# A change to a kernel

A Trainium2 kernel in raw Bass. Each change is traced through the code before it is run; then its result is given, and at the end why.

## The inputs

From the reference program:

~~~python
D_MODEL = 1024
BATCH = 1
SEQ = 256
DEPTH = 4
N_MIXERS = 3
SB_HEADS = 16
SB_HEAD_DIM = D_MODEL // SB_HEADS
SB_BLOCK = 128
SSD_EXPAND = 2
SSD_D_INNER = SSD_EXPAND * D_MODEL
SSD_HEAD_DIM = 64
SSD_HEADS = SSD_D_INNER // SSD_HEAD_DIM
SSD_GROUPS = 8
SSD_HPG = SSD_HEADS // SSD_GROUPS
SSD_STATE = 128
SSD_CONV = 4
SSD_CHUNK = 128
SSD_CONV_DIM = SSD_D_INNER + 2 * SSD_GROUPS * SSD_STATE
SSD_IN_DIM = SSD_D_INNER + SSD_CONV_DIM + SSD_HEADS
SSD_NORM_GROUP = SSD_D_INNER // SSD_GROUPS
SC_WIDTH = 3
D_FF = 2816
RMS_EPS = 1e-6
N_SB_LAYERS = (DEPTH + 2) // 3
N_SSD_LAYERS = (DEPTH + 1) // 3
N_SC_LAYERS = DEPTH // 3
kernel_name = "hybrid_sb_ssd_shortconv_macaron"
_drawn_inputs = setup_inputs
def setup_inputs(seed: int = 0) -> dict:
    key = jax.random.key(seed)
    ks = jax.random.split(key, 24)
    f32 = jnp.float32
    def wn(k, shape, fan_in):
        return jax.random.normal(k, shape, f32) * (fan_in ** -0.5)
    def gain(k, shape):
        return 1.0 + 0.01 * jax.random.normal(k, shape, f32)
    dt0 = jnp.exp(jax.random.uniform(ks[14], (N_SSD_LAYERS, SSD_HEADS), f32)
                  * (np.log(0.1) - np.log(0.001)) + np.log(0.001))
    dt_bias = dt0 + jnp.log(-jnp.expm1(-dt0))
    return {
        "x": jax.random.normal(ks[0], (BATCH, SEQ, D_MODEL), f32),
        "ffn1_norm": gain(ks[1], (DEPTH, D_MODEL)),
        "ffn1_w_gu": wn(ks[2], (DEPTH, D_MODEL, 2 * D_FF), D_MODEL),
        "ffn1_w_down": wn(ks[3], (DEPTH, D_FF, D_MODEL), D_FF),
        "mix_norm": gain(ks[4], (DEPTH, D_MODEL)),
        "ffn2_norm": gain(ks[5], (DEPTH, D_MODEL)),
        "ffn2_w_gu": wn(ks[6], (DEPTH, D_MODEL, 2 * D_FF), D_MODEL),
        "ffn2_w_down": wn(ks[7], (DEPTH, D_FF, D_MODEL), D_FF),
        "sb_w_qkv": wn(ks[8], (N_SB_LAYERS, D_MODEL, 3 * D_MODEL), D_MODEL),
        "sb_w_o": wn(ks[9], (N_SB_LAYERS, D_MODEL, D_MODEL), D_MODEL),
        "ssd_w_in": wn(ks[10], (N_SSD_LAYERS, D_MODEL, SSD_IN_DIM), D_MODEL),
        "ssd_conv_w": wn(ks[11], (N_SSD_LAYERS, SSD_CONV, SSD_CONV_DIM), SSD_CONV),
        "ssd_conv_b": 0.01 * jax.random.normal(ks[12], (N_SSD_LAYERS, SSD_CONV_DIM), f32),
        "ssd_dt_bias": dt_bias,
        "ssd_a_log": jnp.log(jax.random.uniform(ks[15], (N_SSD_LAYERS, SSD_HEADS), f32, 1.0, 16.0)),
        "ssd_d": gain(ks[16], (N_SSD_LAYERS, SSD_HEADS)),
        "ssd_norm": gain(ks[17], (N_SSD_LAYERS, SSD_D_INNER)),
        "ssd_w_out": wn(ks[18], (N_SSD_LAYERS, SSD_D_INNER, D_MODEL), SSD_D_INNER),
        "sc_w_in": wn(ks[19], (N_SC_LAYERS, D_MODEL, 3 * D_MODEL), D_MODEL),
        "sc_conv_w": wn(ks[20], (N_SC_LAYERS, SC_WIDTH, D_MODEL), SC_WIDTH),
        "sc_w_out": wn(ks[21], (N_SC_LAYERS, D_MODEL, D_MODEL), D_MODEL),
        "final_norm": gain(ks[22], (D_MODEL,)),
    }
def setup_inputs(seed=0):
    import zlib
    import numpy as np
    out = dict(_drawn_inputs(seed))
    spreads = {}
    factors = {'ffn1_norm': 5.483,
     'mix_norm': 2.973,
     'ffn2_norm': 7.427,
     'ssd_conv_b': 26.811,
     'ssd_d': 64.0,
     'ssd_norm': 56.256,
     'final_norm': 31.819}
    for name, (base, spread) in spreads.items():
        noise = np.random.default_rng([zlib.crc32(name.encode()), seed]).standard_normal(out[name].shape)
        drawn = base * np.exp(spread * noise) if base else spread * noise
        out[name] = __import__('jax').numpy.asarray(drawn.astype(out[name].dtype))
    for name, factor in factors.items():
        out[name] = (out[name] * factor).astype(out[name].dtype)
    return out
~~~

## The kernel

This version passes the check below. Parts that the changes do not touch are left out, as marked.

~~~python
from contextlib import ExitStack
import concourse.bass as bass
from concourse import mybir
F32 = mybir.dt.float32
F32R = mybir.dt.float32r
ACT = mybir.ActivationFunctionType
ALU = mybir.AluOpType
P = 128
SEQ, D, DFF = 256, 1024, 2816
HALVES = SEQ // P
KD = D // P
NB = D // 512
QUARTERS = NB * HALVES
EPS = 1e-6
# ... lines 15 to 63 left out
PHASES = [("ffn", 0, 0), ("attention", 0, 0), ("ffn", 0, 1),
# ... lines 65 to 68 left out
def build_trunk(nc, x, ffn1_norm, ffn1_w_gu, ffn1_w_down, mix_norm, ffn2_norm, ffn2_w_gu,
# ... lines 70 to 77 left out
    n_phases = len(PHASES)
# ... lines 79 to 83 left out
        return before(p, attention=1, ssd=1, conv=1)
    def raw_base(p):
        return before(p, ssd=3 * SSD_G, conv=2 * KD)
    def chan_base(p):
        return before(p, ssd=4 * SSD_G, conv=KD)
    def tap_base(p):
        return before(p, ssd=3 * 4 * SSD_G, conv=SC_W * KD)
# ... lines 91 to 93 left out
        return before(p, conv=KD)
    def mt_base(p):
        return before(p, attention=KD, ssd=SSD_G, conv=KD)
    def mtp_base(p):
        return before(p, attention=KD, ssd=SSD_G)
# ... lines 99 to 141 left out
    def block_columns(n):
        p = max(q for q in range(n_phases) if base[q] <= n)
# ... lines 144 to 186 left out
    with ctx:
# ... lines 188 to 190 left out
        def sem(name):
            return ctx.enter_context(nc.semaphore(name))
# ... lines 193 to 195 left out
        x_res = sb("x_res", [P, HALVES, D])
# ... lines 197 to 209 left out
        ss = sb("ss", [P, QUARTERS])
        ms = sb("ms", [P, 4])
        rstd = sb("rstd", [P, 2])
        half_rstd = sb("half_rstd", [P, 2])
        rstd_diag = sb("rstd_diag", [P, HALVES, P])
        rstd_row = sb("rstd_row", [P, SEQ])
        neg_half = sb("neg_half", [P, 2])
# ... lines 217 to 228 left out
        xg = area(QUARTERS * 512, True).rearrange("p (i c) -> p i c", i=QUARTERS)
        xn = area(HALVES * D).rearrange("p (h c) -> p h c", h=HALVES)
        squares = area(QUARTERS * 512).rearrange("p (i c) -> p i c", i=QUARTERS)
# ... lines 232 to 240 left out
        v_sb = area(HALVES * 2 * D, True).rearrange("p (h c) -> p h c", h=HALVES)
# ... lines 242 to 251 left out
        z_sb = area(HALVES * SSD_INNER).rearrange("p (h c) -> p h c", h=HALVES)
# ... lines 253 to 271 left out
        acum = sb("acum", [P, CH])
        neg_lower_r = sb("neg_lower_r", [P, P], F32R)
        neg_ones_r = sb("neg_ones_r", [P, P], F32R)
        ident_r = sb("ident_r", [P, P], F32R)
        bar_r = sb("bar_r", [P, P], F32R)
        sp_hi, sp_lo = (m[:, KD:KD + 5, :].rearrange("p k t -> p (k t)")[:, 0:3 * 384].rearrange("p (b c) -> p b c", b=3)
                        for m in (mt_hi, mt_lo))
        dta_hi = sb("dta_hi", [P, CH], F32R)
        dta_lo = sb("dta_lo", [P, CH], F32R)
        upper_r = sb("upper_r", [P, P], F32R)
        acum_t = sb("acum_t", [CH, P])
        e_off = sb("e_off", [P, SSD_HEADS])
        to_end = sb("to_end", [P, SSD_HEADS])
        yss = sb("yss", [P, 2])
        yms = sb("yms", [P, 4])
        yrstd = sb("yrstd", [P, 2])
        bank = [ctx.enter_context(nc.psum_tensor(f"bank{i}", [P, 512], F32)) for i in range(8)]
        up = bank[4:6]
        tb = bank[6:8]
        z_bank = bank[4:7]
        def o_bank(pair):
            return bank[3] if pair in (1, 3, 5) else bank[7]
        def acc(i):
            return bank[i]
        stage_in = [sem(f"stage_in{i}") for i in range(STAGE_SLOTS)]
        hi_done = sem("hi_done")
        lo_done = sem("lo_done")
        block_used = sem("block_used")
        x_in = [sem(f"x_in{n}") for n in range(NB)]
        norms_in = sem("norms_in")
        par_in = sem("par_in")
        bc_in = sem("bc_in")
        gain_in = sem("gain_in")
        out_done = sem("out_done")
        const_zero = sem("const_zero")
        const_done = sem("const_done")
        par_ps = sem("par_ps")
        par_sb = sem("par_sb")
        acc_ready = sem("acc_ready")
        x_updated = sem("x_updated")
        sq_done = sem("sq_done")
        rms_step = sem("rms_step")
        rstd_done = sem("rstd_done")
        diag_done = sem("diag_done")
        xs_scaled = sem("xs_scaled")
        xs2_hi_done = sem("xs2_hi_done")
        xs2_lo_done = sem("xs2_lo_done")
# ... lines 319 to 325 stand in the diff
        xt_lo_done = sem("xt_lo_done")
        half_done = sem("half_done")
        x_summed = sem("x_summed")
        a2_in = sem("a2_in")
        a3_in = sem("a3_in")
        xs_hi_done = sem("xs_hi_done")
        xs_lo_done = sem("xs_lo_done")
        w_summed = sem("w_summed")
        part_copied = sem("part_copied")
        part_summed = sem("part_summed")
        silu_done = sem("silu_done")
        gated = sem("gated")
        ht_ps = sem("ht_ps")
        ht_hi_done = sem("ht_hi_done")
        ht_lo_done = sem("ht_lo_done")
        mt_ps = sem("mt_ps")
        mt_src = sem("mt_src")
        mt_hi_done = sem("mt_hi_done")
        mt_lo_done = sem("mt_lo_done")
        squared_done = sem("squared_done")
        u_normed = sem("u_normed")
        dta_split = sem("dta_split")
        dt_copied, dt_turned = sem("dt_copied"), sem("dt_turned")
        xd_done = sem("xd_done")
        z_silu = sem("z_silu")
        v_ps, v_done = sem("v_ps"), sem("v_done")
        qk_ps, qk_done = sem("qk_ps"), sem("qk_done")
        z_ps, abs_done, exp_done, ln_done = sem("z_ps"), sem("abs_done"), sem("exp_done"), sem("ln_done")
        sp_ready, sp_hi_done, sp_done = sem("sp_ready"), sem("sp_hi_done"), sem("sp_done")
        const_rounded = sem("const_rounded")
        padded = sem("padded")
        cum_ps, log_att_done, att_done = sem("cum_ps"), sem("log_att_done"), sem("att_done")
        dt_act, dt_dve = sem("dt_act"), sem("dt_dve")
        cum2_ps, seg_done, decay_done = sem("cum2_ps"), sem("seg_done"), sem("decay_done")
        acum_t_done, seg_out = sem("acum_t_done"), sem("seg_out")
        seg_in = [sem(f"seg_in{q}") for q in range(4)]
        zz_ps, zz_done = sem("zz_ps"), sem("zz_done")
        raw_ps, tap_first, tap_done, chan_done = sem("raw_ps"), sem("tap_first"), sem("tap_done"), sem("chan_done")
        tok_ps, tok_act, tok_dve = sem("tok_ps"), sem("tok_act"), sem("tok_dve")
        xdt_done = sem("xdt_done")
        wdec_done, hp_ps, hp_done, y_ps = sem("wdec_done"), sem("hp_ps"), sem("hp_done"), sem("y_ps")
        y_step, y_act, y_pool, y_rstd, y_done = sem("y_step"), sem("y_act"), sem("y_pool"), sem("y_rstd"), sem("y_done")
        block = ctx.enter_context(nc.Block())
        def hidden_at(u):
            return 4 * (u % 2)
        def sum_pair(i):
            return tuple(t[:, 2 * KD - 8 + 2 * i:2 * KD - 6 + 2 * i, :].rearrange("p a t -> p (a t)")
                         .rearrange("p (k t) -> p k t", k=4) for t in (mt_hi, mt_lo))
        gain_of = {("ffn", 0): 0, ("ffn", 1): 2 * 4 * KD}
        def down_order(p):
            return (0, 2, 1, 3) if p == n_phases - 1 else (0, 1, 2, 3)
# ... lines 377 to 386 left out
        def entry_pair(p, k):
            if p < n_phases and PHASES[p][0] == "ssd":
# ... lines 389 to 406 left out
        def _(sp):
# ... lines 408 to 419 left out
            after_ssd = 1 + max(q for q in range(n_phases) if PHASES[q][0] == "ssd")
# ... lines 421 to 445 left out
                          .then_inc(done, 16)
                    return
                kh, half = {"G0": (0, 0), "G1": (1, 0), "U0": (0, 1), "U1": (1, 1),
                            "B11": (0, 1), "B12": (0, 0), "B21": (1, 1), "B22": (1, 0)}[name]
                sp.dma_start(to, rows(w_gu[layer], 512 * kh, 4, DFF * half + unit_col(u), 512)).then_inc(done, 16)
            load_norm(0, ffn1_norm, norms_in)
            load_x(0)
            load(0)
            load_x(1)
            load(1)
            load_mixer_vectors()
            for m in range(2, len(loads)):
                load(m)
            sp.dma_start(final_gain, final_norm.rearrange("(a d) -> a d", a=1).to_broadcast([P, D])).then_inc(gain_in, 16)
            def store(i):
                h, cols = i % 2, slice(512 * (i // 2), 512 * (i // 2 + 1))
                sp.dma_start(out[0, h * P:(h + 1) * P, cols], xn[:, h, cols]).then_inc(out_done, 16)
            for count, i in enumerate((0, 2)):
                sp.wait_ge(xn_act, count + 1)
                store(i)
            sp.wait_ge(xn_done, 1)
            store(3)
            sp.wait_ge(out_done, 16 * QUARTERS)
        @block.gpsimd
        def _(pool):
            pool.memset(ident[:, :], 0.0).then_inc(const_zero, 1)
            pool.wait_ge(const_zero, 1)
            pool.affine_select(out=ident[:, :], in_=ident[:, :], compare_op=ALU.not_equal, fill=1.0,
                               base=0, pattern=[[-1, P]], channel_multiplier=1).then_inc(const_done, 1)
            pool.memset(neg_half[:, :], -0.5).then_inc(const_zero, 1)
            pool.memset(ones[:, :], 1.0).then_inc(const_zero, 1)
            pool.memset(upper[:, :], 1.0).then_inc(const_zero, 1)
            pool.memset(neg_lower[:, :], -1.0).then_inc(const_zero, 1)
            pool.memset(neg_ones[:, :], -1.0).then_inc(const_zero, 1)
            pool.memset(bar[:, :], 0.0).then_inc(const_zero, 1)
            pool.wait_ge(const_zero, 7)
            pool.affine_select(out=upper[:, :], in_=upper[:, :], compare_op=ALU.is_ge, fill=0.0,
                               base=0, pattern=[[1, P]], channel_multiplier=-1).then_inc(const_done, 1)
            pool.affine_select(out=neg_lower[:, :], in_=neg_lower[:, :], compare_op=ALU.is_ge, fill=0.0,
                               base=0, pattern=[[-1, P]], channel_multiplier=1).then_inc(const_done, 1)
            pool.affine_select(out=bar[:, :], in_=bar[:, :], compare_op=ALU.is_gt, fill=-1e30,
                               base=0, pattern=[[1, P]], channel_multiplier=-1).then_inc(const_done, 1)
            pool.dma_start(dt_bias_bc[:, :], ssd_dt_bias.to_broadcast([P, SSD_HEADS])).then_inc(bc_in, 16)
            pool.dma_start(a_log_bc[:, :], ssd_a_log.to_broadcast([P, SSD_HEADS])).then_inc(bc_in, 16)
            pool.dma_start(d_bc[:, :], ssd_d.to_broadcast([P, SSD_HEADS])).then_inc(bc_in, 16)
            def root(mean, t, result, step_sem, first, done, scale):
                pool.tensor_scalar(t[:, 2:4], mean, scale, EPS, ALU.mult, ALU.add).then_inc(step_sem, 1)
# ... lines 493 to 505 stand in the diff
                pool.wait_ge(rms_step, 2 * p + 1)
                root(ms[:, 0:2], ms, rstd[:, :], rms_step, 2 * p + 2, rstd_done, 1.0 / D)
                pool.wait_ge(rstd_done, p + 1)
                if PHASES[p][0] == "ffn":
                    pool.tensor_scalar(half_rstd[:, :], rstd[:, :], 0.5, None, ALU.mult).then_inc(half_done, 1)
                    return
                if rows_before(p) >= 1:
                    pool.wait_ge(row_ps, rows_before(p))
                for h in range(HALVES):
                    pool.tensor_scalar(rstd_diag[:, h, :], ident[:, :], rstd[:, h:h + 1], None,
                                       ALU.mult).then_inc(diag_done, 1)
                if PHASES[p][0] == "attention":
                    pool.wait_ge(xt_lo_done, QUARTERS * (p + 1))
                    pool.wait_ge(diag_done, 2 * rows_before(p) + 2)
                    n_pad = 3 * nth("attention", p)
                    pool.memset(k_t.rearrange("p b c e t -> p (b c e t)"), 0.0).then_inc(padded, 1)
                    for h in range(HALVES):
                        pool.wait_ge(padded, n_pad + h + 1)
                        pool.memset(v_sb[:, h, :].rearrange("p (q s) -> p q s", s=256)[:, :, 64:192], 0.0).then_inc(padded, 1)
            def weight_sums(p):
                _, layer, index = PHASES[p]
                w_gu = (ffn1_w_gu, ffn2_w_gu)[index][layer]
                for u in range(N_UNITS):
                    if UNITS[u] != "S":
                        continue
                    b22 = rows(w_gu, 512, 4, unit_col(u), 512)
                    other, to = home[p, u, "B12"][0], home[p, u, "B11"][0]
                    pool.wait_ge(w_summed, 2 * sums_before(nth("ffn", p), u) + SUM_STEP["A1"])
                    pool.dma_start(stage[other][:, :].rearrange("p (k c) -> p k c", k=4), b22,
                                   accum_op=ALU.add).then_inc(a3_in, 16)
                    pool.wait_ge(lo_done, base[p] + FFN_ORDER.index((u, "A1")) + 1)
                    pool.dma_start(stage[to][:, :].rearrange("p (k c) -> p k c", k=4), b22,
                                   accum_op=ALU.add).then_inc(a2_in, 16)
            for p in range(n_phases):
                phase_rstd(p)
                if p < n_phases and PHASES[p][0] == "ffn":
                    weight_sums(p)
                if p < n_phases and PHASES[p][0] == "ssd":
                    def y_root(g):
                        pool.wait_ge(y_act, 2 * (g + 1))
                        root(yss[:, :], yms, yrstd[:, :], y_pool, g + 1, y_rstd, 1.0 / (SSD_INNER // SSD_G))
                    pool.wait_ge(xs2_lo_done, QUARTERS)
                    pool.wait_ge(acum_t_done, 1)
                    pool.dma_start(seg_rows, acum_t[:, :]).then_inc(seg_out, 16)
                    pool.wait_ge(seg_out, 16)
                    for q in range(4):
                        if q >= 1:
                            pool.wait_ge(block_used, base[p] + 4 + q)
                        rows_ = seg_rows[16 * q:16 * (q + 1), :].rearrange("(a h) l -> a (h l)", a=1)
                        pool.dma_start(decay[:, q // 2, 4 * (q % 2):4 * (q % 2 + 1), :, :].rearrange("p g r l -> p (g r l)"),
                                       rows_.to_broadcast([P, 16 * P])).then_inc(seg_in[q], 16)
                    for g in range(SSD_G):
# ... lines 558 to 561 left out
                        for c in range(2):
                            d = decay[:, c, g, :, :]
                            pool.tensor_tensor(d, d, cb[:, c:c + 1, :].to_broadcast([P, SSD_HPG, P]),
# ... lines 565 to 568 left out
        def _(act):
            def split(n):
# ... lines 571 to 573 left out
                p = max(r for r in range(n_phases) if base[r] <= n)
# ... lines 575 to 587 left out
            def entry(p):
                kind = PHASES[p][0] if p < n_phases else None
                def square(i):
# ... lines 591 to 593 left out
                    else:
                        act.wait_ge(x_updated, QUARTERS * (p - 1) + down_order(p - 1).index(i) + 1)
                    act.activation(squares[:, i, :], x_res[:, h, 512 * n:512 * (n + 1)], ACT.Square,
                                   scale=1.0 if kind is not None else D ** -0.5,
                                   accum_out=ss[:, i:i + 1]).then_inc(sq_done, 1)
                def normed(i, count):
                    h, n = i % 2, i // 2
                    act.wait_ge(rstd_done, n_phases + h + 1)
                    act.wait_ge(xn_gained, count)
                    xq = xn[:, h, 512 * n:512 * (n + 1)]
                    act.activation(xq, xq, ACT.Copy, scale=rstd[:, h:h + 1]).then_inc(xn_act, 1)
                def x_hi(i):
                    h, n = i % 2, i // 2
                    act.wait_ge(xg_done, QUARTERS * p + i + 1)
# ... lines 608 to 620 left out
                if p == 0:
                    x_hi(0)
                    act.wait_ge(stage_in[slot_of[0]], loaded[0])
                    for k in range(4):
                        w = slice(512 * k, 512 * (k + 1))
                        mm = act.activation(w_hi[0][:, w], stage[slot_of[0]][:, w], ACT.Copy)
                        mm.then_inc(first_hi if k < 3 else hi_done, 1)
# ... lines 628 to 648 left out
            def ffn(p):
                f, b0 = nth("ffn", p), base[p]
                def silu(u, i, cols, source):
                    if u == 0:
                        act.wait_ge(rstd_done, p + 1)
                    for h in range(HALVES):
# ... lines 655 to 657 left out
                        act.activation(sg[:, h, 0:cols], source(h), ACT.Silu,
                                       scale=rstd[:, h:h + 1]).then_inc(silu_done, 1)
                def silu_summed(u, h):
                    act.wait_ge(part_summed, 5 * sums_before(f, u) + 3 + h)
                    act.activation(sg[:, h, :], sg[:, h, :], ACT.Silu, scale=rstd[:, h:h + 1]).then_inc(silu_done, 1)
# ... lines 663 to 710 left out
            def attention(p):
# ... lines 712 to 718 left out
                act.wait_ge(rstd_done, p + 1)
                for n in range(NB):
                    for h in range(HALVES):
# ... lines 722 to 727 left out
                        act.activation(v_sb[:, h, D * n:D * (n + 1)].rearrange("p (q s c) -> p q s c", q=4, s=4)[:, :, 0:4:3, :],
                                       bank[4 + 2 * n + h][:, :].rearrange("p (q e c) -> p q e c", q=4, e=2),
                                       ACT.Copy, scale=rstd[:, h:h + 1]).then_inc(v_done, 1)
# ... lines 731 to 765 left out
            def ssd(p):
# ... lines 767 to 773 left out
                for i in range(QUARTERS):
# ... lines 775 to 786 left out
                def z_copy(n, halves=(0, 1)):
                    for h in halves:
# ... lines 789 to 792 left out
                        act.activation(z_sb[:, h, 512 * n:512 * (n + 1)], up[h][:, :], ACT.Copy,
                                       scale=rstd[:, h:h + 1]).then_inc(zz_done, 1)
# ... lines 795 to 838 left out
                def y_squares(g):
                    act.wait_ge(y_step, 5 * (g + 1))
                    for h in range(HALVES):
                        act.activation(y_sq[:, h, :], y_sb[:, h, :], ACT.Square,
                                       accum_out=yss[:, h:h + 1]).then_inc(y_act, 1)
                def y_scale(g):
                    act.wait_ge(y_rstd, g + 1)
                    for h in range(HALVES):
# ... lines 847 to 910 left out
            entry(n_phases)
        @block.vector
        def _(dve):
# ... lines 914 to 920 left out
            def by_column(columns, rest):
                return columns.unsqueeze(2).to_broadcast([P, columns.shape[1], rest])
            def update(p, i):
# ... lines 924 to 929 left out
                dve.scalar_tensor_tensor(xq, acc(i)[:, :], half_rstd[:, h:h + 1] if kind == "ffn" else 1.0, xq,
                                         ALU.mult, ALU.add).then_inc(x_updated, 1)
            def entry(p):
                kind = PHASES[p][0] if p < n_phases else None
# ... lines 934 to 936 left out
                def gain(i):
                    n = i // 2
                    dve.wait_ge(xt_ps, QUARTERS * p + i + 1)
# ... lines 940 to 943 left out
                def lo(i):
                    dve.wait_ge(xt_hi_done, QUARTERS * p + i + 1)
                    hi, lo_ = entry_quarter(p, i)
                    dve.tensor_tensor(lo_, xg[:, i, :].rearrange("p (k t) -> p k t", k=4),
                                      hi.bitcast(F32), ALU.subtract).then_inc(xt_lo_done, 1)
                if p == 0:
                    gain(0)
                    gain(1)
                    for k in range(4):
                        w = slice(512 * k, 512 * (k + 1))
                        if k < 3:
                            dve.wait_ge(first_hi, k + 1)
                        else:
                            dve.wait_ge(hi_done, 1)
                        dve.tensor_tensor(w_lo[0][:, w], stage[slot_of[0]][:, w], w_hi[0][:, w].bitcast(F32),
                                          ALU.subtract).then_inc(first_lo if k < 3 else lo_done, 1)
                    lo(0)
                    lo(1)
                    split(1)
                    gain(2)
                    gain(3)
                    lo(2)
                    lo(3)
                    return
                if kind is not None:
                    upd(0)
                    upd(1)
                    gain(0)
                    upd(2)
                    gain(1)
                    lo(0)
                    upd(3)
                    gain(2)
                    lo(1)
                    split(base[p] + 1)
                    gain(3)
                    lo(2)
                    lo(3)
                    return
                def gained(i, count):
                    h, cols = i % 2, slice(512 * (i // 2), 512 * (i // 2 + 1))
                    dve.wait_ge(x_updated, QUARTERS * (p - 1) + count)
                    dve.tensor_tensor(xn[:, h, cols], x_res[:, h, cols], final_gain[:, cols], ALU.mult)\
                       .then_inc(xn_gained, 1)
                dve.wait_ge(gain_in, 16)
                upd(0)
                gained(0, 1)
                upd(2)
                gained(2, 2)
# ... lines 993 to 998 stand in the diff
                dve.tensor_scalar(xn[:, 1, 512:1024], xn[:, 1, 512:1024], rstd[:, 1:2], None,
                                  ALU.mult).then_inc(xn_done, 1)
            def ffn(p):
                f, b0 = nth("ffn", p), base[p]
                def hidden(u, i, cols, source):
                    for h in range(HALVES):
                        dve.wait_ge(silu_done, 2 * (N_UNITS * f + u) + h + 1)
                        dve.wait_ge(block_used, b0 + i + 1)
                        dve.tensor_tensor(hid[:, h, 0:cols], source(h), sg[:, h, 0:cols], ALU.mult).then_inc(gated, 1)
                def hidden_summed(u, h):
                    dve.wait_ge(silu_done, 2 * (N_UNITS * f + u) + h + 1)
                    dve.wait_ge(part_summed, 5 * sums_before(f, u) + (2, 5)[h])
                    dve.tensor_tensor(hid[:, h, :], hid[:, h, :], sg[:, h, :], ALU.mult).then_inc(gated, 1)
                def part_sum(u, to, a, b, copies, op):
                    dve.wait_ge(part_copied, 3 * sums_before(f, u) + copies)
                    dve.tensor_tensor(to, a, b, op).then_inc(part_summed, 1)
                def hidden_lo(u):
                    for b in range(down_parts(u)):
                        dve.wait_ge(ht_hi_done, hidden_banks_before(f, u) + b + 1)
                        k = hidden_at(u) + 2 * b
                        dve.tensor_tensor(mt_lo[:, k:k + 2, :], tb[b][:, :].rearrange("p (j t) -> p j t", j=2),
                                          mt_hi[:, k:k + 2, :].bitcast(F32), ALU.subtract).then_inc(ht_lo_done, 1)
                def weight_sum(u, name):
                    w = lambda b: stage[home[p, u, b][0]][:, :]
                    done = len(SUM_STEP) * sums_before(f, u)
                    if name == "A1":
                        dve.wait_ge(stage_in[home[p, u, "B12"][0]], home[p, u, "B12"][1])
                        to, a, b = w("B11"), w("B12"), w("B11")
                    elif name == "A3":
                        dve.wait_ge(stage_in[home[p, u, "B22"][0]], home[p, u, "B22"][1])
                        to, a, b = w("B12"), w("B22"), w("B12")
                    elif name == "A2":
                        to, a, b = w("B11"), w("B22"), w("B11")
                    else:
                        if BY_DMA:
                            dve.wait_ge(a2_in, 16 * (sums_before(f, u) + 1))
                        else:
                            dve.wait_ge(w_summed, done + SUM_STEP["A2"])
                        to, a, b = w("B21"), w("B21"), w("B11")
                    dve.tensor_tensor(to, a, b, ALU.add).then_inc(w_summed, 1)
                def x_sums():
                    for i, (a, b, op) in enumerate(((xg[:, 1, :], xg[:, 3, :], ALU.subtract),
                                                    (x_sum[:, 0, :], xg[:, 0, :], ALU.subtract),
                                                    (xg[:, 0, :], xg[:, 1, :], ALU.subtract),
                                                    (xg[:, 2, :], x_sum[:, 1, :], ALU.add))):
                        if i in (1, 3):
                            dve.wait_ge(x_summed, 4 * f + i)
# ... lines 1046 to 1052 left out
                def released(u, name, i):
# ... lines 1054 to 1060 left out
                    elif name == "B21":
                        dve.wait_ge(block_used, b0 + i + 1)
                        part_sum(u, hid[:, 0, :], bank[7][:, :], p1, 1, ALU.add)
# ... lines 1064 to 1067 left out
                    elif name == "A4":
                        dve.wait_ge(block_used, b0 + i + 1)
                        part_sum(u, hid[:, 1, :], bank[6][:, :], p16, 3, ALU.add)
# ... lines 1071 to 1096 left out
            def attention(p):
# ... lines 1098 to 1127 left out
                for j in range(4):
                    for m in range(HEADS_PER_J):
# ... lines 1130 to 1141 left out
                        dve.scalar_tensor_tensor(softplus[:, h % 2, :], z_bank[h % 3][:, 0:384], 0.0,
                                                 z_soft[:, h % 2, :], ALU.max, ALU.add).then_inc(sp_ready, 1)
# ... lines 1144 to 1158 left out
            def ssd(p):
# ... lines 1160 to 1162 left out
                both = lambda v: v.unsqueeze(1).to_broadcast([P, 2, SSD_HEADS])
                pair = lambda v: v.rearrange("p (c h) -> p c h", c=2)
                dve.wait_ge(row_done, rows_before(p) + 1)
                for i in range(QUARTERS):
                    h = i % 2
                    x4 = xg[:, i, :].rearrange("p (k t) -> p k t", k=4)
                    dve.tensor_tensor(x4, x4, rstd_row[:, h * P:(h + 1) * P].unsqueeze(1).to_broadcast([P, 4, P]),
# ... lines 1170 to 1173 left out
                dve.wait_ge(rstd_done, p + 1)
                dve.wait_ge(bc_in, 48)
                dve.wait_ge(dt_turned, 1)
                for h in range(HALVES):
                    cols = slice(SSD_HEADS * h, SSD_HEADS * (h + 1))
                    mm = dve.scalar_tensor_tensor(row(0)[:, cols], bank[1][:, cols], rstd[:, h:h + 1], dt_bias_bc[:, :],
                                                  ALU.mult, ALU.add)
                mm.then_inc(dt_dve, 1)
                dve.wait_ge(dt_act, 3)
                chain(dt_dve, 2, dve.tensor_scalar(row(4), row(2), 1.0, None, ALU.add))
# ... lines 1184 to 1187 left out
                chain(dt_dve, 7, dve.scalar_tensor_tensor(row(4), row(0), 0.0, row(3), ALU.max, ALU.add))
                chain(dt_dve, 8, dve.tensor_tensor(row(6), row(4), row(5), ALU.add))
# ... lines 1190 to 1207 left out
                for i in range(QUARTERS):
# ... lines 1209 to 1218 left out
                def taps(g, c0):
                    for i in range(1, SSD_CONV):
                        for c in (c0, c0 + 1):
# ... lines 1222 to 1226 left out
                            dve.scalar_tensor_tensor(chan[:, c, i:SEQ], bank[c][:, 0:SEQ - i], par[:, t:t + 1],
                                                     chan[:, c, i:SEQ], ALU.mult, ALU.add).then_inc(tap_done, 1)
                def heads(v):
                    return v.rearrange("p (r d) -> p r d", r=SSD_HPG)
                def y_rows(g):
# ... lines 1232 to 1234 left out
                    dve.tensor_tensor(y_sb[:, 0, :], up[0][:, 0:256], xd[:, 0, :], ALU.add).then_inc(y_step, 1)
                    dve.tensor_tensor(heads(y_sb[:, 1, :]), heads(up[1][:, 256:512]),
                                      by_column(e_off[:, h0:h0 + SSD_HPG], SSD_P), ALU.mult).then_inc(y_step, 1)
                    chain(y_step, 5 * g + 3, dve.tensor_tensor(xd[:, 1, :], up[0][:, 256:512], xd[:, 1, :], ALU.add))
                    chain(y_step, 5 * g + 4, dve.tensor_tensor(y_sb[:, 1, :], y_sb[:, 1, :], xd[:, 1, :], ALU.add))
# ... lines 1240 to 1252 left out
                for g in range(SSD_G):
# ... lines 1254 to 1259 left out
                    for h in range(HALVES):
# ... lines 1261 to 1266 left out
                    dve.tensor_tensor(cb[:, :, :], tb[1][:, 0:256].rearrange("p (c l) -> p c l", c=2),
                                      upper[:, :].unsqueeze(1).to_broadcast([P, 2, P]), ALU.mult).then_inc(tok_dve, 1)
# ... lines 1269 to 1277 left out
                    dve.tensor_tensor(xd.rearrange("p h (r d) -> p h r d", r=SSD_HPG),
                                      tb[0][:, :].rearrange("p (h r d) -> p h r d", h=2, r=SSD_HPG),
                                      d_bc[:, h0:h0 + SSD_HPG].unsqueeze(1).unsqueeze(3)
                                      .to_broadcast([P, 2, SSD_HPG, SSD_P]), ALU.mult).then_inc(xd_done, 1)
# ... lines 1282 to 1287 left out
            def conv_mixer(p):
# ... lines 1289 to 1294 left out
                for j in range(KD):
# ... lines 1296 to 1308 left out
                    for i in range(1, SC_W):
                        t = SCTAPS + (SC_W - 1 - i) * KD + j
                        dve.scalar_tensor_tensor(u_sb[:, b, i:SEQ], ch[:, b, 0:SEQ - i], par[:, t:t + 1],
                                                 u_sb[:, b, i:SEQ], ALU.mult, ALU.add).then_inc(tap_done, 1)
# ... lines 1313 to 1323 left out
            for p, (kind, _, _) in enumerate(PHASES):
                entry(p)
                if p == 0:
# ... lines 1327 to 1329 left out
                    dve.tensor_copy(ident_r[:, :], ident[:, :]).then_inc(const_rounded, 1)
                    dve.tensor_copy(bar_r[:, :], bar[:, :]).then_inc(const_rounded, 1)
                {"ffn": ffn, "attention": attention, "ssd": ssd, "conv": conv_mixer}[kind](p)
            entry(n_phases)
        @block.tensor
        def _(pe):
# ... lines 1336 to 1342 left out
            def w_stationary(out_, x_, w, passes, start, stop):
                for a, b in passes:
                    mm = pe.matmul(out_, w[b], x_[a], start=start and (a, b) == (0, 0), stop=stop and (a, b) == (1, 0),
                                   skip_group_check=True)
# ... lines 1347 to 1354 left out
            def transpose_entry(p, i):
                if p >= n_phases:
# ... lines 1357 to 1360 left out
                else:
                    pe.wait_ge(x_updated, QUARTERS * (p - 1) + i + 1)
                if i >= 2:
                    pe.wait_ge(xg_done, QUARTERS * p + i - 1)
# ... lines 1365 to 1368 left out
            def entry_early(p, i):
                if p < n_phases and i >= 1:
# ... lines 1371 to 1375 left out
            def entry_last(p):
                transpose_entry(p, QUARTERS - 1)
            def rstd_to_row(p):
# ... lines 1379 to 1381 left out
                pe.wait_ge(xg_done, QUARTERS * (p + 1))
                for h in range(HALVES):
                    mm = pe.matmul(tb[1][:, h * P:(h + 1) * P], ones[:, :], rstd_diag[:, h, :], start=True, stop=True)
                mm.then_inc(row_ps, 1)
            def ffn(p):
# ... lines 1387 to 1397 left out
                def up_banks_free(u):
                    if u == 0:
                        pe.wait_ge(xg_done, QUARTERS * (p + 1))
# ... lines 1401 to 1404 left out
                def opening_block():
                    for k in range(4):
                        if k < 3:
                            pe.wait_ge(first_hi, k + 1)
                        else:
                            pe.wait_ge(hi_done, 1)
                        for h in range(HALVES):
# ... lines 1412 to 1415 left out
                        if k < 3:
                            pe.wait_ge(first_lo, k + 1)
                        else:
                            block_in(0)
                        for h in range(HALVES):
# ... lines 1421 to 1424 left out
                    for h in range(HALVES):
# ... lines 1426 to 1430 left out
                def first_block(n, kh):
                    for passes in parts_of(True):
                        for h in range(HALVES):
                            if PASSES[0] in passes:
                                pe.wait_ge(xt_hi_done, QUARTERS * p + 2 * kh + h + 1)
                            else:
                                pe.wait_ge(xt_lo_done, QUARTERS * p + 2 * kh + h + 1)
# ... lines 1438 to 1443 left out
                def plain_block(n, kh, first_bank):
                    for h in range(HALVES):
# ... lines 1446 to 1450 left out
                def product(n, out_, x_, start, stop):
                    for k in range(4):
                        x, w = x_(k), w_pair(n, 512 * k, 512)
                        for a, b in PASSES:
                            mm = pe.matmul(out_[:, :], x[a], w[b], start=start and k == 0 and (a, b) == (0, 0),
                                           stop=stop and k == 3 and (a, b) == (1, 0), skip_group_check=True)
# ... lines 1457 to 1461 left out
                def down(u, j, n):
                    first, last = u == 0 and j == 0, u == N_UNITS - 1 and j == down_parts(u) - 1
                    pe.wait_ge(ht_lo_done, hidden_banks_before(f, u) + j + 1)
                    for i in down_order(p) if last else range(QUARTERS):
# ... lines 1466 to 1478 left out
                def hidden_transpose(u):
                    pe.wait_ge(gated, 2 * (N_UNITS * f + u + 1))
                    for b in range(down_parts(u)):
                        for c in range(2):
                            for h in range(HALVES):
# ... lines 1484 to 1487 left out
                for i, (u, name) in enumerate(FFN_ORDER):
# ... lines 1489 to 1493 left out
                    elif name in ("G0", "G1") and u == 0:
                        first_block(n, int(name[1]))
                        if name == "G1" and p == 0:
                            pe.wait_ge(xg_done, QUARTERS)
# ... lines 1498 to 1552 left out
            def out_projection(p, from_kq=0):
                for kq in range(from_kq, out_blocks(PHASES[p][0])[1]):
                    for nb in range(NB):
                        for h in range(HALVES):
# ... lines 1557 to 1562 left out
                    mm.then_inc(signal, 1)
            def attention(p):
                a, b0 = nth("attention", p), base[p]
                for nb in range(NB):
                    for kh in range(2):
                        n = b0 + 2 * nb + kh
                        block_in(n)
                        if nb == 0:
                            pe.wait_ge(xt_hi_done, QUARTERS * p + 2 * kh + 2)
                        for passes in parts_of(nb == 0):
                            if passes == PASSES[2:]:
                                pe.wait_ge(xt_lo_done, QUARTERS * p + 2 * kh + 2)
                            for h in range(HALVES):
                                if nb == 1 and kh == 0 and h == 1:
                                    pe.wait_ge(row_done, rows_before(p) + 1)
                                for k in range(4):
                                    mm = x_stationary(bank[4 + 2 * nb + h][:, :], x_pair(4 * kh + k, h * P, P),
                                                      w_pair(n, 512 * k, 512), passes,
                                                      start=kh == 0 and k == 0, stop=kh == 1 and k == 3)
                                if kh == 1 and h == 0 and PASSES[2] in passes:
                                    mm.then_inc(v_ps, 1)
                                if nb == 0 and kh == 0 and h == 0 and PASSES[0] in passes:
                                    entry_last(p)
                        mm.then_inc(block_used, 1)
                        if nb == 0 and kh == 1:
                            rstd_to_row(p)
                def qk_slice(j, s):
                    kh, c = divmod(s, 4)
                    n = b0 + 4 + 2 * j + kh
                    if c == 0:
                        block_in(n)
                    if kh == 0 and j >= 1:
                        pe.wait_ge(qk_done, 4 * (4 * a + j - 1) + 2 * (c // 2 + 1))
                    by_channel(n, kh, c, 512, bank[c // 2][:, SEQ * (c % 2):SEQ * (c % 2 + 1)],
                               block_used if c == 3 else (qk_ps if kh == 1 else None), opens_bank=c % 2 == 0)
                def scores(h):
                    j, m = divmod(h, HEADS_PER_J)
                    H = HEADS * a + h
                    pe.wait_ge(qk_done, 4 * (4 * a + j + 1))
                    if h >= 3:
                        pe.wait_ge(log_att_done, H - 2)
                    elif h == 0:
                        pe.wait_ge(v_done, 4 * a + 2)
                    elif h == 2:
                        pe.wait_ge(v_done, 4 * a + 3)
                    if h == 0:
                        pe.wait_ge(padded, 3 * (a + 1))
# ... lines 1610 to 1620 stand in the diff
                    pe.wait_ge(sp_done, H + 1)
                    z = z_bank[h % 3]
                    for part in (sp_hi, sp_lo):
                        pe.matmul(z[:, 0:SEQ + P], neg_lower_r[:, :], part[:, h % 3, :], start=False, stop=True,
                                  skip_group_check=True)
                    for part in (sp_hi, sp_lo):
                        mm = pe.matmul(z[:, P:SEQ], neg_ones_r[:, :], part[:, h % 3, SEQ:SEQ + P], start=False, stop=True,
                                       skip_group_check=True)
                    mm.then_inc(cum_ps, 1)
                def values(h):
                    j, m = divmod(h, HEADS_PER_J)
                    pe.wait_ge(att_done, HEADS * a + h + 1)
                    pair = h // 2
                    if h == 0:
                        pe.wait_ge(v_done, 4 * (a + 1))
                    if h % 2 == 0 and pair >= 2:
                        pe.wait_ge(mt_lo_done, mt_base(p) + (pair if pair == 7 else pair - 1))
                    w = att[:, h % 2, :]
                    v = lambda kb: v_sb[:, kb, P * h:P * (h + 1)]
                    o = o_bank(pair)[:, 0:SEQ]
                    pe.matmul(o[:, 0:SEQ], v(0), w[:, 0:SEQ], start=h % 2 == 0, stop=True, skip_group_check=True)
                    mm = pe.matmul(o[:, P:SEQ], v(1), w[:, SEQ:SEQ + P], start=False, stop=True, skip_group_check=True)
                    if h % 2:
                        mm.then_inc(mt_ps, 1)
                def fill(parts):
                    for e in parts:
                        kq, i, ks = (0, e // 2, range(2 * (e % 2), 2 * (e % 2) + 2)) if e < 8 else (1, e - 8, range(2))
                        if kq == 0 and i < 2:
                            pe.wait_ge(qk_done, 4 * (4 * a + 3) + 2 * (i + 1))
                        elif kq == 0 and i == 3:
                            pe.wait_ge(mt_lo_done, mt_base(p) + 6)
                        out_part(p, kq, i // 2, i % 2, ks)
                for s in range(8):
                    qk_slice(0, s)
                for h in range(HEADS):
                    j, m = divmod(h, HEADS_PER_J)
                    if j < 3:
                        qk_slice(j + 1, 2 * m)
                        qk_slice(j + 1, 2 * m + 1)
                    else:
                        fill(FILLERS[m])
                    if h >= 2:
                        cumulate(h - 2)
                    scores(h)
                    if h >= 3:
                        values(h - 3)
                fill(LAST_FILLERS[0])
# ... lines 1668 to 1675 left out
                for i in range(QUARTERS):
                    out_part(p, 1, i // 2, i % 2, range(2, 4))
            def ssd(p):
# ... lines 1679 to 1682 left out
                def dt_block():
                    block_in(b0 + 1)
                    pe.wait_ge(xt_lo_done, QUARTERS * (p + 1))
# ... lines 1686 to 1690 left out
                def dt_turn():
                    pe.wait_ge(dt_copied, 1)
                    for h in range(HALVES):
# ... lines 1694 to 1706 left out
                for nb in range(4):
                    for kh in range(2):
# ... lines 1709 to 1712 left out
                        for passes in parts_of(n == b0):
                            for h in range(HALVES):
                                if n == b0 and PASSES[0] in passes:
                                    pe.wait_ge(xt_hi_done, QUARTERS * p + h + 1)
                                elif n == b0:
                                    pe.wait_ge(xt_lo_done, QUARTERS * p + h + 1)
# ... lines 1719 to 1735 left out
                def xbc_slice(g, s):
# ... lines 1737 to 1740 left out
                    if g == s == 0:
                        pe.wait_ge(xs2_lo_done, QUARTERS)
# ... lines 1743 to 1746 left out
                def x_to_tokens(g):
# ... lines 1748 to 1752 left out
                    for h in range(HALVES):
# ... lines 1754 to 1783 left out
                def y_transpose(g):
                    pe.wait_ge(y_done, 2 * (g + 1))
                    for c in range(2):
                        for h in range(HALVES):
# ... lines 1788 to 1813 left out
                for nb in range(NB):
                    for h in range(HALVES):
# ... lines 1816 to 1818 left out
            def conv_mixer(p):
                b0 = base[p]
                for j in range(KD):
                    if j >= 2:
                        pe.wait_ge(mt_src, src_base(p) + j - 1)
                    for kh in range(2):
                        n = b0 + 2 * j + kh
                        block_in(n)
                        if j == 0:
                            pe.wait_ge(xt_hi_done, QUARTERS * p + 2 * kh + 2)
                        for passes in parts_of(j == 0):
                            if passes == PASSES[2:]:
                                pe.wait_ge(xt_lo_done, QUARTERS * p + 2 * kh + 2)
# ... lines 1832 to 1876 left out
~~~

## The check

Each version is built for the chip and then run in the instruction-level simulator with its race detector on. The run must end, and the outputs must be finite and agree with the reference within bounds. A version can fail by a data race, a semaphore race, a deadlock, NaN or inf, wrong values, a read of memory that it has not written, or a refusal by the build. The simulator fills memory that was never written with NaN and refuses most reads of bytes that still belong to an earlier tile.

## Change 1, to the kernel above

~~~diff
--- before.py
+++ after.py
@@ -319,7 +319,7 @@
         row_ps = sem("row_ps")
         row_done = sem("row_done")
         xn_done, xn_act, xn_gained = sem("xn_done"), sem("xn_act"), sem("xn_gained")
-        first_hi, first_lo = sem("first_hi"), sem("first_lo")
+        first_hi, first_lo, last_step = sem("first_hi"), sem("first_lo"), sem("last_step")
         xt_ps = sem("xt_ps")
         xg_done = sem("xg_done")
         xt_hi_done = sem("xt_hi_done")
@@ -493,13 +493,13 @@
                 pool.wait_ge(step_sem, first)
                 pool.tensor_tensor(result, t[:, 2:4], neg_half[:, :], ALU.pow).then_inc(done, 1)
             def final_rstd():
-                for h in range(HALVES):
-                    pool.wait_ge(sq_done, QUARTERS * n_phases + 2 * (h + 1))
-                    pool.tensor_scalar(ms[:, 2 + h:3 + h], ss[:, 2 + h:3 + h], ss[:, h:h + 1], EPS,
-                                       ALU.add, ALU.add).then_inc(rms_step, 1)
-                    pool.wait_ge(rms_step, 2 * n_phases + h + 1)
-                    pool.tensor_tensor(rstd[:, h:h + 1], ms[:, 2 + h:3 + h], neg_half[:, 0:1],
-                                       ALU.pow).then_inc(rstd_done, 1)
+                pool.wait_ge(sq_done, QUARTERS * n_phases + 2)
+                pool.tensor_scalar(ms[:, 2:3], ss[:, 2:3], ss[:, 0:1], EPS,
+                                   ALU.add, ALU.add).then_inc(rms_step, 1)
+                pool.wait_ge(rms_step, 2 * n_phases + 1)
+                pool.tensor_tensor(rstd[:, 0:1], ms[:, 2:3], neg_half[:, 0:1], ALU.pow).then_inc(rstd_done, 1)
+                pool.wait_ge(last_step, 1)
+                pool.tensor_tensor(rstd[:, 1:2], ms[:, 3:4], neg_half[:, 0:1], ALU.pow).then_inc(rstd_done, 1)
             def phase_rstd(p):
                 pool.wait_ge(sq_done, QUARTERS * (p + 1))
                 pool.tensor_tensor(ms[:, 0:2], ss[:, 0:2], ss[:, 2:4], ALU.add).then_inc(rms_step, 1)
@@ -993,6 +993,8 @@
                 upd(1)
                 upd(3)
                 gained(1, 3)
+                dve.wait_ge(sq_done, QUARTERS * n_phases + 4)
+                dve.tensor_scalar(ms[:, 3:4], ss[:, 3:4], ss[:, 1:2], EPS, ALU.add, ALU.add).then_inc(last_step, 1)
                 gained(3, 4)
                 dve.wait_ge(rstd_done, n_phases + 2)
                 dve.wait_ge(xn_gained, 4)
@@ -1610,11 +1612,11 @@
                         pe.wait_ge(const_rounded, 4)
                     kk, qq = k_t[:, j % 2, m // 2, m % 2, :], q_t[:, j % 2, m // 2, :]
                     z = z_bank[h % 3]
-                    pe.matmul(z[:, 0:SEQ], kk[:, 0:P], qq, start=True, stop=True, skip_group_check=True)
+                    pe.matmul(z[:, 0:SEQ + P].rearrange("p (b c) -> p b c", b=3)[:, 0:3:2, :], ident_r[:, :],
+                              bar_r[:, :].unsqueeze(1).to_broadcast([P, 2, P]), start=True, stop=True,
+                              skip_group_check=True)
+                    pe.matmul(z[:, 0:SEQ], kk[:, 0:P], qq, start=False, stop=True, skip_group_check=True)
                     pe.matmul(z[:, SEQ:SEQ + P], kk[:, P:SEQ], qq[:, P:SEQ], start=False, stop=True,
-                              skip_group_check=True)
-                    pe.matmul(z[:, 0:SEQ + P].rearrange("p (b c) -> p b c", b=3)[:, 0:3:2, :], ident_r[:, :],
-                              bar_r[:, :].unsqueeze(1).to_broadcast([P, 2, P]), start=False, stop=True,
                               skip_group_check=True).then_inc(z_ps, 1)
                 def cumulate(h):
                     H = HEADS * a + h
~~~

### Trace

1. Hunks in order.
 - Semaphores: a new `last_step` is created beside `first_hi, first_lo`.
 - Pool `final_rstd`: the two-trip loop becomes straight code. Half 0 keeps its sum on Pool (`ms[:, 2:3]`, `rms_step`). Half 1 keeps only the `pow` on Pool, reading `ms[:, 3:4]`, writing `rstd[:, 1:2]`, waiting on `last_step`.
 - Vector `entry(n_phases)`: between `gained(1, 3)` and `gained(3, 4)` come a wait on `sq_done` and a `tensor_scalar` writing `ms[:, 3:4]` from `ss[:, 3:4]`, `ss[:, 1:2]` and EPS.
 - PE `scores`: the mask matmul (`ident_r` by `bar_r`) moves first with `start=True`. The key-block-0 matmul becomes `start=False`. The `z_ps` increment now sits on the key-block-1 matmul.

2. Are the right squares finished when half 0 is summed? The last phase is an ffn ending with `down_order` (0, 2, 1, 3). With n = `n_phases`, the wait `QUARTERS * n_phases + 2` is the old h=0 value, since 2*(0+1)=2. It reads `ss` columns 0 and 2, which belong to h = i % 2 = 0. The square issue order is in left-out lines, but count and columns are those of the removed trip. Column 2 of `ms` is written on Pool, `rms_step` reaches 2n+1, and the pow waits for exactly that.

3. `rms_step` now ends at 2n+1 instead of 2n+2. Is any wait left for 2n+2? Each `phase_rstd(p)` waits for 2p+1 and, through `root(..., 2 * p + 2, ...)`, 2p+2. The largest p is n-1, giving 2n. Only the old h=1 trip used 2n+2, and it is gone, so no printed waiter starves.

4. Half 1 on the Vector engine. `dve.wait_ge(sq_done, QUARTERS * n_phases + 4)` is the old h=1 value, 2*(1+1)=4. All four final squares, with their accumulator outputs in `ss[:, 1]` and `ss[:, 3]`, have then been signalled. Operands are `[P, 1]` fp32 in SBUF with a pointer scalar and an immediate. The Trainium skill's VectorE page allows a `[P, 1]` scalar operand and an fp32 immediate. Both start at partition 0, so quadrants agree. The arithmetic equals the Pool version: (ss3 + ss1) + EPS.

5. Could the Vector write of `ms[:, 3:4]` overtake a Pool read of the same bytes? `root` for phase n-1 writes and reads `t[:, 2:4]`, columns 2 and 3 of `ms`, and its pow increments `rstd_done` to n. ScalarE waits for that in the last ffn: `if u == 0: act.wait_ge(rstd_done, p + 1)`, p+1 = n. The final squares follow on that queue, and the Vector write waits for their `sq_done`. Thus pow of phase n-1, then silu, then square, then Vector write is a chain of waits. In the final part Pool touches only column 2 concurrently: `ms[:, 2:3]` is other bytes. No race there.

6. Pool's read of `ms[:, 3:4]` waits for `last_step` >= 1, which a single increment can meet. Its write of `rstd[:, 1:2]` must follow last-phase readers. ScalarE silu reads are before the squares in queue order, and the squares reach Pool through `sq_done` and `last_step`; Pool's own `half_rstd` read comes before the half-0 sum on the same queue, and Pool's wait for that sum's `rms_step` 2n+1 covers it. The lost direct wait for 4n+4 is therefore carried across by the Vector engine. `rstd_done` is incremented twice by Pool only, n+1 by half 0 and n+2 by half 1, with half 0's pow issued first. Could n+1 be met by half 1's pow? Each core runs its share of the instructions in sequence, so the earlier pow's shares end first, and the old code had the same two increments from one queue.

7. Deadlock through the new Vector wait. Vector order is upd 0, gained 1, upd 2, gained 2, upd 1, upd 3, gained 3, wait 4n+4, gained 4. The squares need `x_updated` up to 4(n-1)+4, all from `upd` calls before the new wait. What may precede a final square on ScalarE is `normed(i, count)` for half 0, which needs `rstd_done` n+1 (Pool, after two squares) and `xn_gained` count. Counts 1 to 3 are all supplied before the new wait. A count of 4 placed before the last square would close a cycle; those call lines are left out, so this stays unresolved on paper, though quarters 0 and 2 are gained as 1 and 2. Pool waits `last_step`, Vector then `rstd_done` n+2: the increment comes before that wait on Vector.

8. The mask matmul, operands first. `ident_r` and `bar_r` come from Vector copies that raise `const_rounded`. The context line `pe.wait_ge(const_rounded, 4)` stands above the first `z` matmul at h=0, so it still precedes the earliest use. The bank waits also stand above: `log_att_done` for h >= 3, `v_done` 4a+2 at h=0 and 4a+3 at h=2. Output view: `z[:, 0:384]` in three blocks of 128, taking 0 and 2, gives columns 0–127 and 256–383, 256 columns against a moving `[P, 2, P]`. One bank, legal.

9. Written bits, run for h=0. The mask matmul with `start=True` clears the whole bank's bits over all four quadrants, and the PSUM page says a strided output sets bits only on the columns it addresses. After it, bits are set on 0–127 and 256–383, clear on 128–255. Key block 0 with `start=False` over 0–255: columns 0–127 add to the mask, 128–255 overwrite. So does old data survive in 128–255? No: the clear bit makes the write replace it, NaN fill or the v product alike. Key block 1 over 256–383 adds to the mask. The result is diagonal blocks plus bar, middle block plain. At h=3 (bank 4 again) the same clearing occurs, and at the last head, h=15, also. `cumulate` then adds over 0–383 with all bits set.

10. Values. Allowed cells: mask is a sum of zeros, then + score, exact. Masked cells: -1e30 + score is the same rounding as score + -1e30. No order effect on finite results; no infinity, since -1e30 fits fp32.

11. `z_ps` on the final matmul: the TensorE page states matmuls complete in program order, so the increment follows all three. Readers counting `z_ps` still get one increment per head. `k_t` and `q_t` reads are now covered by it directly.

12. Weighing: no fault is found. The riskiest new access is the Vector write of `ms[:, 3:4]` against Pool's last-phase pow, closed by `act.wait_ge(rstd_done, p + 1)` feeding `sq_done`. The mixed-bit accumulate is closed by the mask's `start=True`. The remaining doubt is the hidden order of ScalarE's final entry. The forecast is that the version should pass.

Verdict before the run: it passes the check (chance of passing: 90 in 100).

### Result

The version passed the check. It also gave the right result on a Trainium2 chip.

## Why change 1 passed

A near version was refused by the build:

~~~text
AssertionError: tensor_scalar on nc.gpsimd: op0=add and op1=pow must each be one of bypass, add, subtract, mult, max, min, is_equal, is_gt, is_ge, is_le, is_lt, the Pool engine's TENSOR_SCALAR op set (neuron-cc: NCC_IXCG966 "Instruction engine check failed (Pool)"; a bit-vector op pair is a Vector-engine-only form there, NCC_IBIR766). not_equal and the bit-vector ops run on nc.vector.tensor_scalar; divide, pow, mod and abs_max on neither engine's tensor_scalar
  line 1877, in kernel: build_trunk(nc, *args, out)
  line 469, in build_trunk: @block.gpsimd
  line 570, in _: final_rstd()
[cut]
~~~

From that version to this one:

~~~diff
--- before.py
+++ after.py
@@ -320,5 +320,5 @@
         row_done = sem("row_done")
         xn_done, xn_act, xn_gained = sem("xn_done"), sem("xn_act"), sem("xn_gained")
-        first_hi, first_lo = sem("first_hi"), sem("first_lo")
+        first_hi, first_lo, last_step = sem("first_hi"), sem("first_lo"), sem("last_step")
         xt_ps = sem("xt_ps")
         xg_done = sem("xg_done")
@@ -499,9 +499,6 @@
                 pool.wait_ge(rms_step, 2 * n_phases + 1)
                 pool.tensor_tensor(rstd[:, 0:1], ms[:, 2:3], neg_half[:, 0:1], ALU.pow).then_inc(rstd_done, 1)
-                pool.wait_ge(sq_done, QUARTERS * n_phases + 3)
-                pool.tensor_scalar(ms[:, 3:4], ss[:, 1:2], EPS, None, ALU.add).then_inc(rms_step, 1)
-                pool.wait_ge(sq_done, QUARTERS * n_phases + 4)
-                pool.wait_ge(rms_step, 2 * n_phases + 2)
-                pool.tensor_scalar(rstd[:, 1:2], ss[:, 3:4], ms[:, 3:4], -0.5, ALU.add, ALU.pow).then_inc(rstd_done, 1)
+                pool.wait_ge(last_step, 1)
+                pool.tensor_tensor(rstd[:, 1:2], ms[:, 3:4], neg_half[:, 0:1], ALU.pow).then_inc(rstd_done, 1)
             def phase_rstd(p):
                 pool.wait_ge(sq_done, QUARTERS * (p + 1))
@@ -997,4 +994,6 @@
                 upd(3)
                 gained(1, 3)
+                dve.wait_ge(sq_done, QUARTERS * n_phases + 4)
+                dve.tensor_scalar(ms[:, 3:4], ss[:, 3:4], ss[:, 1:2], EPS, ALU.add, ALU.add).then_inc(last_step, 1)
                 gained(3, 4)
                 dve.wait_ge(rstd_done, n_phases + 2)
~~~

The easiest place to break was the fused last step for half 1. The near version ran it on Pool as `pool.tensor_scalar(rstd[:, 1:2], ss[:, 3:4], ms[:, 3:4], -0.5, ALU.add, ALU.pow)`, and the build refused it: of `op0=add and op1=pow`, pow is outside the Pool engine's TENSOR_SCALAR set. The message names the call, `final_rstd()`. The rule comes from that message, which also says pow runs on neither engine's `tensor_scalar`.

The passing version keeps pow only as `pool.tensor_tensor(rstd[:, 1:2], ms[:, 3:4], neg_half[:, 0:1], ALU.pow)`, the same form that `root` uses. The sums go to `dve.tensor_scalar(..., EPS, ALU.add, ALU.add)`, whose two ops are both add.

Moving the sum to another engine needs new ordering. `dve.wait_ge(sq_done, QUARTERS * n_phases + 4)` puts all four final squares before the sum, and `pool.wait_ge(last_step, 1)` puts the sum before the pow, with one increment able to meet it. The earlier pow's read of `ms` is ordered before the Vector write through `act.wait_ge(rstd_done, p + 1)` and the squares that follow on that queue. Removing either new wait was not run.

The trace in hindsight. Steps 4 to 7 decided it: the Vector sum's operands, the reuse of `ms[:, 3:4]`, the `last_step` hand-over and the absence of a cycle. Recounted, `rms_step` ends at 2n+1 with no printed waiter above 2n+1, and the Vector wait asks for 4n+4, the four final squares.

In the final part, legality was tested only for the Vector sum, in step 4. The trace never asked which ops Pool's `tensor_scalar` admits, the limit the near version broke; here Pool's only `tensor_scalar` in the final part uses add and add.

Step 7 left open the `normed` calls, which are not printed; the result shows no cycle there. Step 2 also left the square issue order to unprinted lines.

To carry over. When arithmetic is fused or moved between Pool and Vector, check each op of a `tensor_scalar` against the engine's op set, pow in particular, and then find the semaphore that orders the moved write before the remaining read.
